# A change to a kernel

A Trainium2 kernel in raw Bass. Each change is traced through the code before it is run; then its result is given, and at the end why.

## The inputs

From the reference program:

~~~python
D_MODEL = 1024
BATCH = 1
SEQ = 512
DEPTH = 1
DEC_BATCH = 8
DEC_SEQ = 1
PAST_LEN = 1024
PAGE_SIZE = 128
MIX_WIDTH = D_MODEL
MLA_WIDTH = D_MODEL // 2
POOL_WIDTH = MIX_WIDTH - MLA_WIDTH
MLA_HEADS = 4
V_HEAD = MLA_WIDTH // MLA_HEADS
QK_NOPE = 128
QK_ROPE = 64
Q_LORA = 384
KV_LORA = 256
MLA_SCALE = (QK_NOPE + QK_ROPE) ** -0.5
Q_BLOCK = 128
POOL_WINDOWS = (2, 4, 8, 16)
POOL_GROUPS = len(POOL_WINDOWS)
POOL_GROUP_W = POOL_WIDTH // POOL_GROUPS
POOL_STATE = max(POOL_WINDOWS) - 1
N_MEM = 256
MEM_HEADS = 4
MEM_HEAD_DIM = D_MODEL // MEM_HEADS
MEM_SCALE = MEM_HEAD_DIM ** -0.5
D_FF = -(-8 * D_MODEL // (3 * 256)) * 256
IN_WIDTH = Q_LORA + KV_LORA + QK_ROPE + POOL_WIDTH
ROPE_THETA = 10000.0
EPS = 1e-6
kernel_name = "hymba_mla_pool_memxattn_step"
~~~

The reference program's inputs, by name, type and shape:

~~~text
x_prompt: float32 [1, 512, 1024]
x_sample: float32 [8, 1, 1024]
mem_prompt: float32 [1, 256, 1024]
cache_kv_latent: float32 [1, 80, 128, 256]
cache_k_rope: float32 [1, 80, 128, 64]
cache_pool: float32 [1, 8, 15, 512]
cache_mem_k: float32 [1, 8, 256, 4, 256]
cache_mem_v: float32 [1, 8, 256, 4, 256]
page_table: int32 [8, 8]
norm_mix: float32 [1, 1024]
w_in: float32 [1, 1024, 1216]
q_norm: float32 [1, 384]
w_uq: float32 [1, 384, 768]
kv_norm: float32 [1, 256]
w_uk: float32 [1, 256, 4, 128]
w_uv: float32 [1, 256, 4, 128]
w_pool: float32 [1, 4, 128, 128]
pool_scale: float32 [1, 512]
w_out: float32 [1, 1024, 1024]
norm_x: float32 [1, 1024]
mem_norm: float32 [1, 1024]
w_xq: float32 [1, 1024, 1024]
w_mk: float32 [1, 1024, 1024]
w_mv: float32 [1, 1024, 1024]
w_xo: float32 [1, 1024, 1024]
norm_ffn: float32 [1, 1024]
w_gate: float32 [1, 1024, 2816]
w_up: float32 [1, 1024, 2816]
w_down: float32 [1, 2816, 1024]
norm_final: float32 [1024]
~~~

## The kernel

This version passes the check below. Parts that the changes do not touch are left out, as marked.

~~~python
from contextlib import ExitStack
import numpy as np
import concourse.bass as bass
from concourse import mybir
F32 = mybir.dt.float32
F32R = mybir.dt.float32r
I32 = mybir.dt.int32
U32 = mybir.dt.uint32
ALU = mybir.AluOpType
ACT = mybir.ActivationFunctionType
AX = mybir.AxisListType.X
P = 128
D = 1024
KD = D // P
TP = 512
NB = 8
T = TP + NB
TH = T // 2
HALF = [(0, TH), (TH, T)]
PROMPT = [(0, TH), (TH, TP)]
NH = 4
QL, KVL, RP, PW = 384, 256, 64, 512
NOPE = 128
QH = NOPE + RP
# ... lines 25 to 33 left out
NST = 15
EPS = 1e-6
MLA_SCALE = float(QH) ** -0.5
MEM_SCALE = float(MD) ** -0.5
BIG = -3.0e38
G_MIX, G_X, G_FFN, G_FIN, G_MEM, G_PS, G_Q, G_KV = 0, 8, 16, 24, 32, 40, 44, 47
NG = 49
NC_CONST = 3 * P + 2 * T + 4 * 16 + 1 + NB
# ... lines 42 to 53 stand in the diff
S_MV = S_MK + KD
S_XQ = S_MV + KD
S_XO = S_XQ + KD
# ... lines 57 to 62 left out
        self.at = {k: n for n, k in enumerate(keys)}
# ... lines 64 to 68 left out
def bank_order():
    o = [("gain",), ("xs",)] + [("xt", c) for c in range(KD)] + [("cp",)] + [("wuk", h) for h in range(NH)]
    for m in range(10):
        o += [("in", m, f) for f in (0, 1)]
        if m == 1:
            o += [("ssq", "n1", f) for f in (0, 1)]
        if m == 3:
            o += [("rotk", f) for f in (0, 1)]
# ... lines 77 to 90 stand in the diff
        o += [("pt",) + us[n]]
        if n + 3 < len(us):
            o += [("s",) + us[n + 3]]
# ... lines 94 to 124 left out
    return o
def val_order():
    o = [("gT",), ("xs1",)] + [("x1", c) for c in range(KD)] + [("cpT",)]
# ... lines 128 to 141 stand in the diff
    o += [("negm",) + us[0], ("negm",) + us[1], ("rs",) + us[0]]
    for n in range(len(us)):
        o += [("rs",) + v for v in us[n + 1:n + 2]] + [("negm",) + v for v in us[n + 2:n + 3]]
# ... lines 145 to 162 left out
        if m in (5, 6):
            o += [("y", t, m - 5) for t in range(5)]
    o += [("ms", "nz"), ("z", 0), ("z", 1), ("yinv",)] + [("yout", t) for t in (0, 2, 4)]
# ... lines 166 to 184 stand in the diff
            o += [("pv", h - 1)]
    o += [("pv", NH - 1), ("ot",), ("uvs",)]
    for m in range(KD):
# ... lines 188 to 203 left out
ROOTS = ["n1", "nkv", "nq", "mem", "nx", "nf", "nz"]
# ... lines 205 to 215 left out
def build(nc, a, consts, outs):
    (y_p, y_s, o_kvp, o_krp, o_poolp, o_mk, o_mv, o_kvs, o_krs, o_pools) = outs
    BANK, VAL, SPLIT = Order(bank_order()), Order(val_order()), Order(split_order())
    ctx = ExitStack()
    with ctx:
        base = -(-nc.sbuf_base // 64) * 64
        RB = T * 4
# ... lines 223 to 228 left out
        def at(name, shape, dt, offset):
            return nc.alloc_sbuf_tensor_at(name, [P] + shape, dt, offset=offset)
# ... lines 231 to 236 left out
        ident = keep("ident", [P])
        perm = keep("perm", [P])
# ... lines 239 to 243 left out
        ones = keep("ones", [P])
# ... lines 245 to 249 left out
        acc = keep("acc", [T])
# ... lines 251 to 253 left out
        rq = keep("rq", [4 + NB])
        q_scale = keep("q_scale", [4])
        ident_r = at("ident_r", [P], F32R, o_tmp + 2560)
        mask_r = at("mask_r", [P], F32R, o_tmp + 3072)
        qls = keep("qls", [2, NB, NH])
# ... lines 259 to 271 left out
        a0 = take(16 * RB)
        A_hi = at("A_hi", [KD, T], F32R, a0)
        A_lo = at("A_lo", [KD, T], F32R, a0 + KD * RB)
# ... lines 275 to 279 left out
        cT = keep("cT", [2, T])
        kr = keep("kr", [T])
        cT_hi = keep("cT_hi", [2, TP], F32R)
        cT_lo = keep("cT_lo", [2, TP], F32R)
# ... lines 284 to 287 left out
        wukT = keep("wukT", [NH, KVL])
# ... lines 289 to 294 left out
        o_ring = take(20480)
        x_nat = at("x_nat", [5, D], F32, o_ring)
        up = at("up", [4, NST + T], F32, o_ring)
        ws1 = at("ws1", [NST + T], F32, o_ring + 8576)
        ws2 = at("ws2", [NST + T], F32, o_ring + 10720)
# ... lines 300 to 307 stand in the diff
        cq = at("cq", [3, T], F32, o_ol)
        qx = at("qx", [2, T], F32, o_ol)
        krx = at("krx", [T], F32, o_ol + 3 * RB)
        kn_hi = at("kn_hi", [NH, TP], F32R, b0)
        kn_lo = at("kn_lo", [NH, TP], F32R, b0 + 8192)
        qr = at("qr", [NH, T], F32R, b0 + 16384)
        o_b3 = b0 + 16384 + 4 * RB
        pm_hi = [A_hi[:, 4 + g, :] for g in range(4)]
        pm_lo = [A_lo[:, 4 + g, :] for g in range(4)]
# ... lines 317 to 325 stand in the diff
        q_by = q_diag[:, 0:NK * NB * G16].rearrange("p (x i h) -> p x i h", i=P // SQ, h=NH)
        place = keep("place", [P + SQ])
        o_pool = where["at"]
        cp_T = at("cp_T", [4, NB * NST], F32, o_pool)
        copies = at("copies", [P // SQ, P // SQ, SQ], F32, o_pool + TPP * RP * 4)
        CB, RPB = TPP * KVL * 4, TPP * RP * 4
# ... lines 332 to 339 left out
        S = at("S", [TPP, SQ], F32, o_s)
# ... lines 341 to 349 left out
        qs = at("qs", [NH, NB], F32, take(128))
# ... lines 351 to 395 left out
        def sem(name):
            return ctx.enter_context(nc.semaphore(name))
# ... lines 398 to 404 left out
        root = sem("root")
        sums = sem("sums")
        dve_step, act_step, gp_step = sem("dve_step"), sem("act_step"), sem("gp_step")
# ... lines 408 to 416 left out
        folded = sem("folded")
        q_zero = sem("q_zero")
        q_built = sem("q_built")
# ... lines 420 to 425 stand in the diff
        prob_scaled = sem("prob_scaled")
        pad_set = sem("pad_set")
        past_mixed = sem("past_mixed")
# ... lines 429 to 436 left out
        stored = sem("stored")
# ... lines 438 to 443 left out
        def gain(row):
            return gT[:, row:row + 1]
        def full(eng, key):
            n = BANK[key]
            eng.wait_ge(bank_full[n % RING], n // RING + 1)
            return ps[:, n % RING]
        own_frees = [0] * RING
        free_count = {}
        for n, key in enumerate(bank_order()):
# ... lines 453 to 455 left out
        def freed(eng, key):
            if key[0] in BY_LOW:
                eng.wait_ge(lo, SPLIT[key] + 1)
            elif key[0] in BY_VALUE:
                eng.wait_ge(val, VAL[BY_VALUE[key[0]](*key[1:])] + 1)
            elif key[0] == "sc":
                eng.wait_ge(part_set, key[1] + 1)
            else:
                eng.wait_ge(bank_free[BANK[key] % RING], free_count[key])
# ... lines 465 to 467 left out
        w_in, w_uq, w_uv = a["w_in"][0], a["w_uq"][0], a["w_uv"][0]
        def columns(w, c0, k0=0, k1=KD, n=P):
            return w[k0 * P:k1 * P, c0:c0 + n].rearrange("(k p) n -> p k n", p=P)
# ... lines 471 to 488 stand in the diff
            for m in range(KD):
                slot(KD, P, [(0, P, columns(a[name][0], m * P))])
        for j in range(NF):
            for name in ("w_gate", "w_up"):
                slot(KD, P, [(0, P, columns(a[name][0], j * P))])
# ... lines 494 to 501 left out
        def used(eng, s):
# ... lines 503 to 511 left out
            elif s >= S_XO:
                full(eng, ("xo", s - S_XO, 1))
            elif s >= S_XQ:
                full(eng, ("xq", s - S_XQ, 1))
            elif s >= S_MK:
# ... lines 517 to 523 stand in the diff
                full(eng, ("in", s - S_IN, 1))
        def pieces(s):
            n = slots[s][0] * slots[s][1]
            return [(0, n // 2), (n // 2, n)]
        def w(s, k, c0=0, n=P):
            o = k * slots[s][1] + c0
            return whi[:, s % SPL, o:o + n], wlo[:, s % SPL, o:o + n]
# ... lines 531 to 542 left out
        def _(sp):
# ... lines 544 to 565 left out
            sp.dma_start(wuk_raw[:, :, :], a["w_uk"][0].rearrange("(k p) h n -> p k (h n)", p=P)).then_inc(wuk_in, 16)
            sp.dma_start(cp_nat[0:NB * NST, :], a["cache_pool"][0].rearrange("b t c -> (b t) c")).then_inc(cp_in, 16)
# ... lines 568 to 570 left out
            for i in range(NPG):
                rows = slice(i * P // NPG, (i + 1) * P // NPG)
                sp.dma_start(page_ids[rows, :], a["page_table"][:, i:i + 1].rearrange("b o -> o b")
                             .to_broadcast([P // NPG, NB]), allow_slow_non_contiguous=True).then_inc(ids_in, 16)
            sp.dma_start(o_pools[0, :, 0:NST - 1, :], a["cache_pool"][0, :, 1:NST, :]).then_inc(stored, 16)
# ... lines 576 to 590 left out
            for s in range(S_XO + 2, NSLOT):
                load_w(s)
                if s == S_DOWN + 6:
                    full(sp, ("u", NF - 1, 1))
                    sp.dma_start(g_row[:, :], a["norm_final"].rearrange("(o d) -> o d", o=1).to_broadcast([P, D])).then_inc(g_row_in, 16)
# ... lines 596 to 598 left out
            sp.wait_ge(stored, 16 * 7)
# ... lines 600 to 602 left out
        def _(gp):
            steps, done = [0], [0]
            def step(ins):
                steps[0] += 1
                ins.then_inc(gp_step, 1)
                gp.wait_ge(gp_step, steps[0])
            gp.memset(ones[:, :], 1.0).then_inc(ones_set, 1)
            gp.wait_ge(ones_set, 1)
            def squares(norm, src, chunks, at_):
                prev = {"n1": None, "nkv": "n1", "nq": "nkv", "nx": "nq", "nf": "nx"}[norm]
                for c in range(chunks):
                    for f in (0, 1):
                        if norm == "n1":
                            gp.wait_ge(val, VAL["x1", c] + 1 if f == 0 else VAL["xs1",] + 1)
                        else:
                            gp.wait_ge(val, VAL[src, c, f] + 1)
                        if c == 0 and prev:
                            full(gp, ("ssq", prev) if prev == "nq" else ("ssq", prev, f))
                        c0, c1 = HALF[f]
                        x = at_(c)[:, c0:c1]
                        if c == 0:
                            step(gp.tensor_tensor(acc[:, c0:c1], x, x, ALU.mult))
                        else:
                            step(gp.tensor_tensor(sq[:, :], x, x, ALU.mult))
                            ins = gp.tensor_tensor(acc[:, c0:c1], acc[:, c0:c1], sq[:, :], ALU.add)
                            if c == chunks - 1:
                                ins.then_inc(sums, 1)
                                done[0] += 1
                                gp.wait_ge(sums, done[0])
                            else:
                                step(ins)
            squares("n1", "x1", KD, lambda c: xT[:, c, :])
            full(gp, ("in", 0, 0))
            gp.memset(up[:, :, 0:NST], 0.0).then_inc(pads_set, 1)
            gp.wait_ge(pads_set, 1)
            gp.memset(kl[RP:P, 0, :].bitcast(F32), 0.0).then_inc(pads_set, 1)
            gp.memset(kl[0:RP, 1, :].bitcast(F32), 0.0).then_inc(pads_set, 1)
            gp.wait_ge(pads_set, 3)
            gp.memset(q_diag[:, :], 0.0).then_inc(q_zero, 1)
            gp.wait_ge(q_zero, 1)
# ... lines 643 to 649 stand in the diff
                             ALU.mult, ALU.add).then_inc(rows_known, 1)
            gp.wait_ge(rows_known, 1)
            for n, g in enumerate((3, 2, 1, 0)):
                gp.wait_ge(val, VAL["up", g, 1] + 1)
                if n:
                    gp.wait_ge(val, VAL["pm", g + 1] + 1)
                src = up[:, g, :]
                width = NST + T
                for lvl in range(g + 1):
                    d = 1 << lvl
                    dst = (ws1, ws2)[(g - lvl) % 2]
                    ins = gp.tensor_tensor(dst[:, 2 * d - 1:width], src[:, 2 * d - 1:width], src[:, d - 1:width - d], ALU.add)
                    if lvl == g:
                        ins.then_inc(winsum, 1)
                        gp.wait_ge(winsum, n + 1)
# ... lines 665 to 670 stand in the diff
                if b == 0:
                    full(gp, ("qd",))
                    gp.wait_ge(own_set, 2)
                    gp.wait_ge(val, VAL["sprod",] + 1)
# ... lines 675 to 681 stand in the diff
                    n = src.shape[1]
                    gp.indirect_dma_start(dst.rearrange("p j r -> p (j r)") , None, src[:, :],
                                          bass.IndirectOffsetOnAxis(row_ids[:, :][:, b:b + 1], 0)).then_inc(c_in[b], 16)
            full(gp, ("sc", NB - 1))
            gp.memset(P_pad[:, :], 0.0).then_inc(pad_set, 1)
            squares("nx", "xo1", KD, lambda c: xT[:, c, :])
            for k in (0, 1):
                full(gp, ("qb", NB - 1, k))
            gp.memset(Pv_pad[:, :], 0.0).then_inc(vpad_set, 1)
            squares("nf", "xo2", KD, lambda c: xT[:, c, :])
        @block.scalar
        def _(act):
            splits = [0]
            def split_w(s):
                if s >= NSLOT:
                    return
                act.wait_ge(w_loaded[s % RAW], landed[s])
                if s >= SPL:
                    used(act, s - SPL)
                for c0, c1 in pieces(s):
                    act.activation(whi[:, s % SPL, c0:c1], wraw[:, s % RAW, c0:c1], ACT.Copy).then_inc(w_hi, 1)
            def high(key, dst, src, scale=1.0):
                assert SPLIT[key] == splits[0], key
                splits[0] += 1
                act.activation(dst, src, ACT.Copy, scale=scale).then_inc(hi, 1)
            def after(key):
                act.wait_ge(val, VAL[key] + 1)
            def stage(key, dst, src):
                frees(act.activation(dst, src, ACT.Copy), key)
            def roots(norm, t):
                after(("ms", norm) if norm in ("mem", "nq") else ("ms", norm, 1))
                act.activation(t, t, ACT.Sqrt).then_inc(root, 1)
# ... lines 714 to 726 left out
            act.activation(copies[:, :, :, :], ident[:, :].rearrange("p (k x) -> p k x", x=SQ).unsqueeze(2)
                           .to_broadcast([P, P // SQ, P // SQ, SQ]), ACT.Copy).then_inc(copies_made, 1)
            act.activation(ident_r[:, :], ident[:, :], ACT.Copy).then_inc(mask_made, 1)
            act.activation(mask_r[:, :], mask[:, :], ACT.Copy, scale=1e-8).then_inc(mask_made, 1)
            def gained(m):
                for f, (c0, c1) in enumerate(HALF):
                    after(("cq", m, f))
                    high(("cq", m, f), cqg_hi[:, m, c0:c1], cq[:, m, c0:c1], gain(G_Q + m))
            def pooled(g):
                after(("pm", g))
                high(("pm", g), pm_hi[g], pm[:, :])
            for m in range(10):
# ... lines 739 to 805 stand in the diff
                h, i = us[n]
                b = full(act, ("s", h, i))
                after(("negm", h, i))
                frees(act.activation(prob[i][:, :], b[:, 0:(i + 1) * P], ACT.Exp, bias=stat[:, 1, i:i + 1],
                                     scale=q_scale[:, i:i + 1], accum_out=stat[:, 2, i:i + 1]), ("s", h, i))
# ... lines 811 to 848 left out
            act.activation(srow[0:SQ, 8:9], srow[0:SQ, 7:8], ACT.Exp, bias=srow[0:SQ, 5:6], scale=MLA_SCALE).then_inc(s_exp, 1)
# ... lines 850 to 942 left out
            for m in range(KD):
                for part in range(3):
                    split_w(S_DOWN + 3 * m + part + 2)
                if m == 4:
                    act.activation(y_first[0:1, :], ones[0:1, 0:1], ACT.Sqrt).then_inc(root_ready, 1)
# ... lines 948 to 955 left out
            act.activation(y_rstd[:, :], y_rstd[:, :], ACT.Sqrt).then_inc(root, 1)
# ... lines 957 to 963 left out
        def _(dve):
            steps, splits, vals = [0], [0], [0]
            def step(ins):
                steps[0] += 1
                ins.then_inc(dve_step, 1)
                dve.wait_ge(dve_step, steps[0])
            def value(key, ins):
                assert VAL[key] == vals[0], key
                vals[0] += 1
                ins.then_inc(val, 1)
# ... lines 974 to 983 left out
            def low(key, dst, src, high, g=None):
                assert SPLIT[key] == splits[0], key
                splits[0] += 1
                dve.wait_ge(hi, SPLIT[key] + 1)
                rest(dst, src, high, g).then_inc(lo, 1)
            def split_w(s):
                if s >= NSLOT:
                    return
                for i, (c0, c1) in enumerate(pieces(s)):
                    dve.wait_ge(w_hi, 2 * s + i + 1)
                    rest(wlo[:, s % SPL, c0:c1], wraw[:, s % RAW, c0:c1], whi[:, s % SPL, c0:c1]).then_inc(w_lo, 1)
            def inverse_rms(norm, width, dst):
                for f, (c0, c1) in enumerate(HALF):
                    b = full(dve, ("ssq", norm, f))
                    value(("ms", norm, f), dve.tensor_scalar(dst[:, c0:c1], b[:, 0:TH], 1.0 / width, EPS, ALU.mult, ALU.add))
                dve.wait_ge(root, ROOTS.index(norm) + 1)
# ... lines 1000 to 1014 left out
            dve.tensor_reduce(fold[:, :], ident[:, :].rearrange("p (g x) -> p x g", x=SQ), AX, ALU.add).then_inc(fold_set, 1)
            ins = dve.tensor_copy(gT[:, 0:NG], full(dve, ("gain",))[:, 0:NG])
# ... lines 1017 to 1043 left out
            def evicted(m):
                key = IN_TILES[m]
                for f, (c0, c1) in enumerate(HALF):
                    if key[0] == "cq":
                        dst = cq[:, key[1], c0:c1]
                    elif key[0] == "ckv":
                        dst = cT[:, key[1], c0:c1]
                    elif key[0] == "krx":
                        dst = krx[:, c0:c1]
                    else:
                        dst = up[:, key[1], NST + c0:NST + c1]
                    scaled(("in", m, f), dst, rstd, f, in_value(m, f))
            def gained(m):
                for f, (c0, c1) in enumerate(HALF):
                    low(("cq", m, f), cqg_lo[:, m, c0:c1], cq[:, m, c0:c1], cqg_hi[:, m, c0:c1], gain(G_Q + m))
            def pooled(g, n):
                win = WINDOWS[g]
                x, ws = up[:, g, NST:NST + T], ws1[:, NST:NST + T]
                dve.wait_ge(winsum, n + 1)
                settle()
                own(("up", g, 1))
                step(dve.scalar_tensor_tensor(pm[:, 0:TP], ws[:, 0:TP], 1.0 / win, x[:, 0:TP], ALU.mult, ALU.subtract))
                c = slice(0, win - 1)
                step(dve.tensor_tensor(ps_[:, 1:3, :].rearrange("p a b -> p (a b)")[:, c], ws[:, c], rcnt[:, g, c], ALU.mult))
                dve.tensor_tensor(pm[:, c], ps_[:, 1:3, :].rearrange("p a b -> p (a b)")[:, c], x[:, c], ALU.subtract)
                old = cp_T[:, g, :].rearrange("p (b t) -> p b t", b=NB)[:, :, NST - win + 1:NST]
                step(dve.tensor_reduce(ps_[:, 0, :], old, AX, ALU.add))
                step(dve.tensor_tensor(ps_[:, 0, :], ps_[:, 0, :], x[:, TP:T], ALU.add))
                value(("pm", g), dve.scalar_tensor_tensor(pm[:, TP:T], ps_[:, 0, :], 1.0 / win, x[:, TP:T], ALU.mult, ALU.subtract))
                low(("pm", g), pm_lo[g], pm[:, :], pm_hi[g])
            for m in range(10):
                split_w(S_IN + m + 2)
# ... lines 1076 to 1084 stand in the diff
                    dve.wait_ge(pads_set, 3)
                    for f, (c0, c1) in enumerate(PROMPT):
# ... lines 1087 to 1098 stand in the diff
                        for r in (0, 1):
                            value(("c", r, f), dve.scalar_tensor_tensor(cT[:, r, c0:c1], cT[:, r, c0:c1], gain(G_KV + r),
                                                                        rstd_kv[:, c0:c1], ALU.mult, ALU.mult))
# ... lines 1102 to 1131 stand in the diff
                    rope(qx[:, g, :], qx[:, g, :], ("rotq", g, f), f, ("qr", g, f))
                own(("qr", g, 1))
                for h in (0, 1):
                    dve.tensor_tensor(qrs[0:RP, :, 2 * g + h], qx[RP * h:RP * h + RP, g, TP:T], rq[RP * h:RP * h + RP, 4:4 + NB],
                                      ALU.mult).then_inc(qrs_set, 1)
                for f, (c0, c1) in enumerate(PROMPT):
# ... lines 1138 to 1148 stand in the diff
            dve.wait_ge(qrs_set, NH)
            def over_heads(x):
                return x.unsqueeze(2).to_broadcast([P, NB, NH])
            dve.tensor_tensor(cols[:, 0], qls[:, 0], over_heads(cT[:, 0, TP:T]), ALU.mult)
            dve.tensor_tensor(cols[:, 1], qls[:, 1], over_heads(cT[:, 1, TP:T]), ALU.mult)
            step(dve.tensor_tensor(cols[:, 2], qrs[:, :, :], over_heads(kr[:, TP:T]), ALU.mult))
            step(dve.tensor_tensor(cols[:, 0], cols[:, 0], cols[:, 1], ALU.add))
            value(("sprod",), dve.tensor_tensor(cols[:, 0], cols[:, 0], cols[:, 2], ALU.add))
            for r in (0, 1):
                dve.tensor_copy(own_c[:, r], over_heads(cT[:, r, TP:T])).then_inc(own_set, 1)
            dve.wait_ge(q_zero, 2)
# ... lines 1160 to 1167 stand in the diff
                h, i = us[n]
                b = full(dve, ("s", h, i))
                settle()
                step(dve.reduce_max(stat[:, 0, i:i + 1], b[:, 0:(i + 1) * P], AX))
                value(("negm", h, i), dve.tensor_scalar(stat[:, 1, i:i + 1], stat[:, 0, i:i + 1], q_scale[:, i:i + 1], -1.0,
                                                        ALU.mult, ALU.mult))
            def normalise(n):
# ... lines 1175 to 1178 left out
                else:
                    step(dve.reciprocal(stat[:, 3, i:i + 1], stat[:, 2, i:i + 1]))
                    value(("rs", h, i), dve.tensor_scalar(prob[i][:, :], prob[i][:, :], stat[:, 3, i:i + 1], None, ALU.mult))
            def attended(h):
                dve.wait_ge(pv_done, h + 1)
                low(("pv", h), A_lo[:, h, 0:TP], accO, A_hi[:, h, 0:TP])
# ... lines 1185 to 1191 stand in the diff
                if n + 2 < len(us):
                    maxes(n + 2)
                b = full(dve, ("pt", h, i))
                low(("pt", h, i), PT_lo[i][:, :, :], b[:, 0:(i + 1) * P].rearrange("p (j q) -> p j q", j=i + 1), PT_hi[i][:, :, :])
# ... lines 1196 to 1260 left out
            for m in range(KD):
# ... lines 1262 to 1266 left out
                if m == 1:
                    dve.wait_ge(mem_sq, 2)
                    value(("ms", "mem"), dve.tensor_scalar(mem_ss[:, 2:4], mem_ss[:, 0:2], 1.0 / D, EPS, ALU.mult, ALU.add))
                    dve.wait_ge(root, ROOTS.index("mem") + 1)
# ... lines 1271 to 1290 left out
            for m in range(KD):
# ... lines 1292 to 1297 left out
                dve.tensor_copy(qcs[:, m, :], tmp[:, 2 * (m % 2) + 1, TH - NB:TH]).then_inc(qcs_set, 1)
# ... lines 1299 to 1392 left out
            value(("ms", "nz"), dve.tensor_scalar(y_rstd[:, :], y_rstd[:, :], 1.0 / D, EPS, ALU.mult, ALU.add))
# ... lines 1394 to 1398 left out
            dve.wait_ge(root, ROOTS.index("nz") + 1)
# ... lines 1400 to 1406 left out
        def _(pe):
            uses, order = [0], bank_order()
            def out(key):
                n = BANK[key]
                assert n == uses[0], key
                uses[0] += 1
                if n >= RING:
                    freed(pe, order[n - RING])
                return ps[:, n % RING]
            def filled(ins, key):
                ins.then_inc(bank_full[BANK[key] % RING], 1)
            def after(key):
                pe.wait_ge(val, VAL[key] + 1)
            def split(key):
                pe.wait_ge(lo, SPLIT[key] + 1)
            def weights(s):
                pe.wait_ge(w_lo, 2 * (s + 1))
            def mm3(dst, left, right, first, last):
                pe.matmul(dst, left[0], right[0], start=first, stop=False)
                pe.matmul(dst, left[0], right[1], start=False, stop=False)
                return pe.matmul(dst, left[1], right[0], start=False, stop=last)
# ... lines 1428 to 1433 left out
            def sum_squares(norm, order):
                for f, (c0, c1) in enumerate(HALF):
                    pe.wait_ge(sums, 2 * order + f + 1)
# ... lines 1437 to 1465 left out
            for m in range(10):
# ... lines 1467 to 1471 left out
                if m == 3:
                    for f, (c0, c1) in enumerate(HALF):
                        after(("krx", f))
                        filled(pe.matmul(out(("rotk", f))[:, 0:TH], perm[:, :], krx[:, c0:c1], start=True, stop=True), ("rotk", f))
# ... lines 1476 to 1486 stand in the diff
                    for f, (c0, c1) in enumerate(HALF):
                        if p == 0 and i == 0:
# ... lines 1489 to 1549 stand in the diff
            pe.wait_ge(copies_made, 1)
            n = NB * NH
# ... lines 1552 to 1578 left out
            us = units()
# ... lines 1580 to 1822 left out
def constants():
    f = np.float32
    perm = np.zeros((P, P), f)
# ... lines 1826 to 1858 left out
~~~

## The check

Each version is built for the chip and then run in the instruction-level simulator with its race detector on. The run must end, and the outputs must be finite and agree with the reference within bounds. A version can fail by a data race, a semaphore race, a deadlock, NaN or inf, wrong values, a read of memory that it has not written, or a refusal by the build. The simulator fills memory that was never written with NaN and refuses most reads of bytes that still belong to an earlier tile.

## Change 1, to the kernel above

~~~diff
--- before.py
+++ after.py
@@ -42,12 +42,12 @@
 SQ = 32
 RAW, SPL = 2, 3
 RING = 7
-IN_TILES = [("ckv", 0), ("ckv", 1), ("krx",), ("cq", 0), ("cq", 1), ("cq", 2), ("up", 3), ("up", 2), ("up", 1), ("up", 0)]
+IN_TILES = [("ckv", 0), ("ckv", 1), ("krx",), ("up", 3), ("up", 2), ("up", 1), ("up", 0), ("cq", 0), ("cq", 1), ("cq", 2)]
 S_IN = 0
-S_UQ = S_IN + 10
-S_UK = S_UQ + 3
+S_UK = S_IN + 10
 S_POOL = S_UK + 1
-S_UV = S_POOL + 1
+S_UQ = S_POOL + 1
+S_UV = S_UQ + 3
 S_UVS = S_UV + 1
 S_OUT = S_UVS + 1
 S_MK = S_OUT + KD
@@ -77,14 +77,17 @@
         if m == 4:
             o += [("ssq", "nkv", f) for f in (0, 1)]
         if m == 7:
-            o += [("ssq", "nq")]
+            o += [("ct", t) for t in range(4)] + [("kt",), ("smp",)]
+        if m == 8:
+            o += [("us",), ("ut",)]
+    o += [("kn", h) for h in range(NH)]
+    o += [("py", g, f) for g in (3, 2, 1, 0) for f in (0, 1)]
     o += [("un", h, f) for h in range(NH) for f in (0, 1)]
     o += [("ur", p, f) for p in (0, 1) for f in (0, 1)]
-    o += [("kn", h) for h in range(NH)]
+    o += [("ssq", "nq")]
+    o += [("v", t) for t in range(4)]
     o += [("rotq", g, f) for g in (0, 1) for f in (0, 1)]
-    o += [("py", g, f) for g in (3, 2, 1, 0) for f in (0, 1)]
-    o += [("ct", t) for t in range(4)] + [("kt",), ("smp",), ("us",), ("ut",), ("qls",)]
-    o += [("v", t) for t in range(4)] + [("qd",)]
+    o += [("qls",), ("qd",)]
     us = units()
     o += [("s",) + u for u in us[0:3]] + [("snew",)]
     for n in range(len(us)):
@@ -128,14 +131,15 @@
     o += [("ms", "n1", f) for f in (0, 1)]
     o += [("ckv", r, f) for r in (0, 1) for f in (0, 1)]
     o += [("krx", f) for f in (0, 1)]
-    o += [("cq", m, f) for m in (0, 1) for f in (0, 1)]
+    o += [("up", g, f) for g in (3, 2) for f in (0, 1)]
     o += [("kr", f) for f in (0, 1)]
+    o += [("up", 1, f) for f in (0, 1)]
+    o += [("ms", "nkv", f) for f in (0, 1)] + [("c", r, f) for f in (0, 1) for r in (0, 1)]
+    o += [("pm", 3)] + [("up", 0, f) for f in (0, 1)] + [("pm", 2)]
+    o += [("cq", 0, f) for f in (0, 1)] + [("pm", 1)]
+    o += [("cq", 1, f) for f in (0, 1)] + [("pm", 0)]
     o += [("cq", 2, f) for f in (0, 1)]
-    o += [("ms", "nkv", f) for f in (0, 1)] + [("c", r, f) for f in (0, 1) for r in (0, 1)]
-    o += [("up", g, f) for g in (3, 2, 1) for f in (0, 1)]
-    o += [("ms", "nq"), ("rq",), ("pm", 3)]
-    o += [("up", 0, f) for f in (0, 1)] + [("pm", 2)]
-    o += [("qs", 0), ("pm", 1), ("qs", 1), ("pm", 0), ("qs", 2), ("qs", 3)]
+    o += [("ms", "nq"), ("rq",), ("qs",)]
     o += [("qr", p, f) for p in (0, 1) for f in (0, 1)]
     o += [("qls",), ("sprod",)]
     us = units()
@@ -166,19 +170,15 @@
     return o
 def split_order():
     o = [("x1", c) for c in range(KD)] + [("xs1",)]
-    o += [("cq", m, f) for m in (0, 1) for f in (0, 1)]
     o += [("kr", f) for f in (0, 1)]
-    o += [("cq", 2, f) for f in (0, 1)]
     o += [("c", r, f) for f in (0, 1) for r in (0, 1)]
-    o += [("pm", 3), ("pm", 2)]
-    for h in range(NH):
-        o += [("un", h, f) for f in (0, 1)]
-        if h < 2:
-            o += [("pm", 1 - h)]
+    o += [("pm", 3), ("pm", 2), ("pm", 1)] + [("cq", 0, f) for f in (0, 1)]
+    o += [("pm", 0)] + [("cq", m, f) for m in (1, 2) for f in (0, 1)]
     o += [("kn", h) for h in range(NH)]
+    o += [("py", g, f) for g in (3, 2, 1, 0) for f in (0, 1)]
+    o += [("un", h, f) for h in range(NH) for f in (0, 1)]
+    o += [("v", t) for t in range(4)]
     o += [("qr", g, f) for g in (0, 1) for f in (0, 1)]
-    o += [("py", g, f) for g in (3, 2, 1, 0) for f in (0, 1)]
-    o += [("v", t) for t in range(4)]
     for h, i in units():
         o += [("pt", h, i)]
         if i == 0 and h:
@@ -300,8 +300,6 @@
         pm = at("pm", [T], F32, o_ring + 12864)
         v_hi = at("v_hi", [4, PW], F32R, o_ring)
         v_lo = at("v_lo", [4, PW], F32R, o_ring + 8192)
-        us_nat = at("us_nat", [PW], F32, o_ring + 16384)
-        ut_nat = at("ut_nat", [PW], F32, o_ring + 18432)
         prob = [at(f"prob{i}", [(i + 1) * P], F32, o) for i, o in
                 enumerate((o_tmp + 1024, o_tmp + 1536, o_ring + 16384, o_ring + 17920))]
         o_ol = take(4 * RB)
@@ -317,9 +315,11 @@
         wuk_raw = at("wuk_raw", [2, NH * NOPE], F32, a0)
         gains = at("gains", [P], F32, a0 + 4096)
         cp_nat = at("cp_nat", [PW], F32, a0 + 4096 + 512)
-        c_nat = at("c_nat", [4, KVL], F32, o_b3)
-        kr_nat = at("kr_nat", [4, RP], F32, o_b3 + 4096)
-        smp_nat = at("smp_nat", [KVL + RP], F32, o_b3 + 5120)
+        c_nat = at("c_nat", [4, KVL], F32, a0 + KD * RB)
+        kr_nat = at("kr_nat", [4, RP], F32, a0 + KD * RB + 4096)
+        smp_nat = at("smp_nat", [KVL + RP], F32, a0 + KD * RB + 5120)
+        us_nat = at("us_nat", [PW], F32, a0)
+        ut_nat = at("ut_nat", [PW], F32, a0 + 2048)
         NK = (KVL + RP) // SQ
         G16 = (P // SQ) * NH
         q_diag = keep("q_diag", [NK * NB * G16 + G16])
@@ -420,6 +420,7 @@
         wuk_turned = sem("wuk_turned")
         mask_made = sem("mask_made")
         qrs_set = sem("qrs_set")
+        qs_raw = sem("qs_raw")
         copies_made = sem("copies_made")
         pv_done = sem("pv_done")
         inv_made = sem("inv_made")
@@ -471,18 +472,18 @@
         slots = []
         def slot(k, n, parts):
             slots.append((k, n, parts))
-        in_cols = [384, 512, None, 0, 128, 256, 1088, 960, 832, 704]
+        in_cols = [384, 512, None, 1088, 960, 832, 704, 0, 128, 256]
         for c0 in in_cols:
             if c0 is None:
                 r0 = QL + KVL
                 slot(KD, P, [(0, RP, columns(w_in, r0, n=RP)), (RP, RP, columns(w_in, r0, n=RP))])
             else:
                 slot(KD, P, [(0, P, columns(w_in, c0))])
+        slot(2, PW, [(0, PW, a["w_uk"][0].rearrange("(k p) h n -> p k (h n)", p=P))])
+        slot(4, P, [(0, P, a["w_pool"][0].rearrange("g c d -> c g d"))])
         for h0 in (0, 2):
             slot(KQ, 2 * P, [(P * i, P, columns(w_uq, (h0 + i) * QH, 0, KQ)) for i in (0, 1)])
         slot(KQ, 2 * P, [(RP * i, RP, columns(w_uq, i * QH + NOPE, 0, KQ, RP)) for i in range(NH)])
-        slot(2, PW, [(0, PW, a["w_uk"][0].rearrange("(k p) h n -> p k (h n)", p=P))])
-        slot(4, P, [(0, P, a["w_pool"][0].rearrange("g c d -> c g d"))])
         for _ in range(2):
             slot(2, PW, [(0, PW, w_uv.rearrange("(k p) h v -> p k (h v)", p=P))])
         for name in ("w_out", "w_mk", "w_mv", "w_xq", "w_xo"):
@@ -517,7 +518,7 @@
                 full(eng, ("mm", s - S_MK))
             elif s >= S_OUT:
                 full(eng, ("o", s - S_OUT, 1))
-            elif s >= S_UQ:
+            elif s >= S_UK:
                 full(eng, {S_UQ: ("un", 1, 1), S_UQ + 1: ("un", 3, 1), S_UQ + 2: ("ur", 1, 1), S_UK: ("kn", NH - 1),
                            S_POOL: ("py", 0, 1), S_UV: ("v", 3), S_UVS: ("uvs",)}[s])
             else:
@@ -643,7 +644,6 @@
             gp.memset(place[:, :], 0.0).then_inc(q_zero, 1)
             gp.wait_ge(q_zero, 2)
             squares("nkv", "ckv", 2, lambda c: cT[:, c, :])
-            squares("nq", "cq", 3, lambda c: cq[:, c, :])
             gp.wait_ge(ids_in, 16 * NPG)
             gp.wait_ge(rope_in, 16 * 3)
             gp.tensor_scalar(row_ids[:, :], page_ids[:, :], float(PAGE // TPP), row_in_page[:, 0:1],
@@ -665,6 +665,7 @@
                     else:
                         step(ins)
                     src = dst
+            squares("nq", "cq", 3, lambda c: cq[:, c, :])
             c_rows = a["cache_kv_latent"][0].rearrange("n (p j) r -> (n p) (j r)", j=TPP)
             r_rows = a["cache_k_rope"][0].rearrange("n (p j) r -> (n p) (j r)", j=TPP)
             for b in range(NB):
@@ -675,7 +676,7 @@
                 elif b == 2:
                     gp.wait_ge(lo, SPLIT["qr", 1, 1] + 1)
                 elif b == 3:
-                    gp.wait_ge(stored, 16 * 7)
+                    full(gp, ("in", 9, 1))
                 elif b == 5:
                     gp.wait_ge(pv_done, NH)
                 for dst, src in ((past_c[b], c_rows), (past_r[b], r_rows)):
@@ -739,67 +740,72 @@
                 split_w(S_IN + m + 2)
                 if m == 1:
                     roots("n1", rstd[:, :])
-                if m in (3, 4):
-                    gained(m - 3)
                 if m == 4:
                     for f, (c0, c1) in enumerate(PROMPT):
                         after(("kr", f))
                         high(("kr", f), kk[:, c0:c1], kr[:, c0:c1])
                 if m == 5:
-                    gained(2)
                     roots("nkv", rstd_kv[:, :])
                     for f, (c0, c1) in enumerate(PROMPT):
                         for r in (0, 1):
                             after(("c", r, f))
                             high(("c", r, f), cT_hi[:, r, c0:c1], cT[:, r, c0:c1])
+                    pooled(3)
+                if m == 6:
+                    pooled(2)
+                if m == 7:
+                    pooled(1)
                 if m == 8:
-                    roots("nq", rq[:, :])
-                    pooled(3)
+                    gained(0)
+                    for t in range(4):
+                        stage(("ct", t), c_nat[:, t, :], full(act, ("ct", t))[:, 0:KVL])
+                    stage(("kt",), kr_nat[:, :, :], full(act, ("kt",))[:, 0:4 * RP].rearrange("p (t r) -> p t r", t=4))
+                    stage(("smp",), smp_nat[0:NB, :], full(act, ("smp",))[0:NB, 0:KVL + RP])
+                    freed(act, ("ct", 3))
+                    act.dma_start(o_kvp[0, 0].rearrange("(t p) r -> p t r", p=P), c_nat[:, :, :]).then_inc(stored, 16)
+                    freed(act, ("kt",))
+                    act.dma_start(o_krp[0, 0].rearrange("(t p) r -> p t r", p=P), kr_nat[:, :, :]).then_inc(stored, 16)
+                    freed(act, ("smp",))
+                    act.dma_start(o_kvs[0].rearrange("b t r -> (b t) r"), smp_nat[0:NB, 0:KVL]).then_inc(stored, 16)
+                    act.dma_start(o_krs[0].rearrange("b t r -> (b t) r"), smp_nat[0:NB, KVL:KVL + RP]).then_inc(stored, 16)
+                    pooled(0)
                 if m == 9:
-                    pooled(2)
+                    gained(1)
+                    stage(("us",), us_nat[0:NB, :], full(act, ("us",))[0:NB, :])
+                    stage(("ut",), ut_nat[0:NST, :], full(act, ("ut",))[0:NST, :])
+                    freed(act, ("us",))
+                    act.dma_start(o_pools[0, :, NST - 1, :], us_nat[0:NB, :]).then_inc(stored, 16)
+                    freed(act, ("ut",))
+                    act.dma_start(o_poolp[0, 0], ut_nat[0:NST, :]).then_inc(stored, 16)
+            split_w(S_UQ)
+            gained(2)
             for h in range(NH):
-                if h % 2 == 0:
-                    split_w(S_UQ + h // 2 + 2)
+                high(("kn", h), kn_hi[:, h, :], full(act, ("kn", h)))
+            split_w(S_UQ + 1)
+            for g in (3, 2, 1, 0):
+                for f, (c0, c1) in enumerate(HALF):
+                    high(("py", g, f), A_hi[:, 4 + g, c0:c1], full(act, ("py", g, f))[:, 0:TH], gain(G_PS + g))
+            split_w(S_UQ + 2)
+            act.wait_ge(stored, 16 * 7)
+            for h in range(NH):
+                if h == 2:
+                    split_w(S_UV)
                 for f, (c0, c1) in enumerate(PROMPT):
                     high(("un", h, f), A_hi[:, h, c0:c1], full(act, ("un", h, f))[:, 0:c1 - c0])
-                if h < 2:
-                    pooled(1 - h)
-            split_w(S_POOL)
+            split_w(S_UVS)
+            act.wait_ge(sums, 2 * ROOTS.index("nq") + 2)
             for p in (0, 1):
                 for f, (c0, c1) in enumerate(HALF):
                     stage(("ur", p, f), qx[:, p, c0:c1], full(act, ("ur", p, f))[:, 0:TH])
-            split_w(S_UV)
-            for h in range(NH):
-                high(("kn", h), kn_hi[:, h, :], full(act, ("kn", h)))
-            split_w(S_UVS)
+            split_w(S_OUT)
+            roots("nq", rq[:, :])
+            for t in range(4):
+                high(("v", t), v_hi[:, t, :], full(act, ("v", t)))
             for g in (0, 1):
                 for f, (c0, c1) in enumerate(PROMPT):
                     after(("qr", g, f))
                     act.activation(qr[0:RP, 2 * g, c0:c1], qx[0:RP, g, c0:c1], ACT.Copy)
                     high(("qr", g, f), qr[RP:P, 2 * g + 1, c0:c1], qx[RP:P, g, c0:c1])
-            for g in (3, 2, 1, 0):
-                for f, (c0, c1) in enumerate(HALF):
-                    high(("py", g, f), A_hi[:, 4 + g, c0:c1], full(act, ("py", g, f))[:, 0:TH], gain(G_PS + g))
-            split_w(S_OUT)
-            for t in range(4):
-                stage(("ct", t), c_nat[:, t, :], full(act, ("ct", t))[:, 0:KVL])
-            stage(("kt",), kr_nat[:, :, :], full(act, ("kt",))[:, 0:4 * RP].rearrange("p (t r) -> p t r", t=4))
-            stage(("smp",), smp_nat[0:NB, :], full(act, ("smp",))[0:NB, 0:KVL + RP])
-            stage(("us",), us_nat[0:NB, :], full(act, ("us",))[0:NB, :])
-            stage(("ut",), ut_nat[0:NST, :], full(act, ("ut",))[0:NST, :])
-            freed(act, ("ct", 3))
-            act.dma_start(o_kvp[0, 0].rearrange("(t p) r -> p t r", p=P), c_nat[:, :, :]).then_inc(stored, 16)
-            freed(act, ("kt",))
-            act.dma_start(o_krp[0, 0].rearrange("(t p) r -> p t r", p=P), kr_nat[:, :, :]).then_inc(stored, 16)
-            freed(act, ("smp",))
-            act.dma_start(o_kvs[0].rearrange("b t r -> (b t) r"), smp_nat[0:NB, 0:KVL]).then_inc(stored, 16)
-            act.dma_start(o_krs[0].rearrange("b t r -> (b t) r"), smp_nat[0:NB, KVL:KVL + RP]).then_inc(stored, 16)
-            freed(act, ("us",))
-            act.dma_start(o_pools[0, :, NST - 1, :], us_nat[0:NB, :]).then_inc(stored, 16)
-            freed(act, ("ut",))
-            act.dma_start(o_poolp[0, 0], ut_nat[0:NST, :]).then_inc(stored, 16)
-            for t in range(4):
-                high(("v", t), v_hi[:, t, :], full(act, ("v", t)))
             split_w(S_OUT + 1)
             us = units()
             def exps(n):
@@ -1076,9 +1082,9 @@
                 if m == 1:
                     inverse_rms("n1", D, rstd)
                     evicted(0)
+                if m:
+                    evicted(m)
                 if m == 4:
-                    evicted(4)
-                    gained(1)
                     dve.wait_ge(rope_in, 48)
                     for f, (c0, c1) in enumerate(PROMPT):
                         rope(krx, kr, ("rotk", f), f, ("kr", f))
@@ -1087,12 +1093,7 @@
                         dve.wait_ge(hi, SPLIT["kr", f] + 1)
                         rest(kl[0:RP, 0, c0:c1], kr[0:RP, c0:c1], kk[0:RP, c0:c1])
                         low(("kr", f), kl[RP:P, 1, c0:c1], kr[RP:P, c0:c1], kk[RP:P, c0:c1])
-                elif m:
-                    evicted(m)
-                if m == 3:
-                    gained(0)
                 if m == 5:
-                    gained(2)
                     inverse_rms("nkv", KVL, rstd_kv)
                     settle()
                     for f, (c0, c1) in enumerate(HALF):
@@ -1102,30 +1103,43 @@
                     for f, (c0, c1) in enumerate(PROMPT):
                         for r in (0, 1):
                             low(("c", r, f), cT_lo[:, r, c0:c1], cT[:, r, c0:c1], cT_hi[:, r, c0:c1])
-                if m == 8:
-                    value(("ms", "nq"), dve.tensor_scalar(rq[:, :], full(dve, ("ssq", "nq"))[:, 0:4 + NB], 1.0 / QL, EPS, ALU.mult, ALU.add))
-                    dve.wait_ge(root, ROOTS.index("nq") + 1)
-                    step(dve.reciprocal(rq[:, :], rq[:, :]))
-                    value(("rq",), dve.tensor_scalar(q_scale[:, :], rq[:, 0:4], MLA_SCALE, None, ALU.mult))
                     pooled(3, 0)
+                if m in (6, 7, 8):
+                    if m == 8:
+                        gained(0)
+                    pooled(8 - m, m - 5)
                 if m == 9:
-                    pooled(2, 1)
+                    gained(1)
+            split_w(S_UQ)
+            gained(2)
             for h in range(NH):
-                if h % 2 == 0:
-                    split_w(S_UQ + h // 2 + 2)
+                low(("kn", h), kn_lo[:, h, :], full(dve, ("kn", h)), kn_hi[:, h, :])
+            split_w(S_UQ + 1)
+            for g in (3, 2, 1, 0):
+                for f, (c0, c1) in enumerate(HALF):
+                    low(("py", g, f), A_lo[:, 4 + g, c0:c1], full(dve, ("py", g, f))[:, 0:TH], A_hi[:, 4 + g, c0:c1],
+                        gain(G_PS + g))
+            split_w(S_UQ + 2)
+            dve.wait_ge(stored, 16 * 7)
+            for h in range(NH):
+                if h == 2:
+                    split_w(S_UV)
                 for f, (c0, c1) in enumerate(PROMPT):
                     b = full(dve, ("un", h, f))
                     if f:
                         dve.wait_ge(hi, SPLIT["un", h, f] + 1)
-                        value(("qs", h), dve.tensor_tensor(qs[:, h, :], b[:, TH - NB:TH], rq[:, 4:4 + NB], ALU.mult))
+                        dve.tensor_copy(qs[:, h, :], b[:, TH - NB:TH]).then_inc(qs_raw, 1)
                     low(("un", h, f), A_lo[:, h, c0:c1], b[:, 0:c1 - c0], A_hi[:, h, c0:c1])
-                if h < 2:
-                    pooled(1 - h, 2 + h)
-            split_w(S_POOL)
-            split_w(S_UV)
-            for h in range(NH):
-                low(("kn", h), kn_lo[:, h, :], full(dve, ("kn", h)), kn_hi[:, h, :])
             split_w(S_UVS)
+            split_w(S_OUT)
+            value(("ms", "nq"), dve.tensor_scalar(rq[:, :], full(dve, ("ssq", "nq"))[:, 0:4 + NB], 1.0 / QL, EPS, ALU.mult, ALU.add))
+            dve.wait_ge(root, ROOTS.index("nq") + 1)
+            step(dve.reciprocal(rq[:, :], rq[:, :]))
+            value(("rq",), dve.tensor_scalar(q_scale[:, :], rq[:, 0:4], MLA_SCALE, None, ALU.mult))
+            dve.wait_ge(qs_raw, NH)
+            value(("qs",), dve.tensor_tensor(qs[:, :, :], qs[:, :, :], rq[:, 4:4 + NB].unsqueeze(1).to_broadcast([P, NH, NB]), ALU.mult))
+            for t in range(4):
+                low(("v", t), v_lo[:, t, :], full(dve, ("v", t)), v_hi[:, t, :])
             for g in (0, 1):
                 for f in (0, 1):
                     freed(dve, ("ur", g, f))
@@ -1138,11 +1152,6 @@
                     dve.wait_ge(hi, SPLIT["qr", g, f] + 1)
                     rest(qr[RP:P, 2 * g, c0:c1], qx[0:RP, g, c0:c1], qr[0:RP, 2 * g, c0:c1])
                     low(("qr", g, f), qr[0:RP, 2 * g + 1, c0:c1], qx[RP:P, g, c0:c1], qr[RP:P, 2 * g + 1, c0:c1])
-            for g in (3, 2, 1, 0):
-                for f, (c0, c1) in enumerate(HALF):
-                    low(("py", g, f), A_lo[:, 4 + g, c0:c1], full(dve, ("py", g, f))[:, 0:TH], A_hi[:, 4 + g, c0:c1],
-                        gain(G_PS + g))
-            split_w(S_OUT)
             ins = dve.tensor_copy(qls[:, :, :, :], full(dve, ("qls",))[:, 0:2 * NH * NB].rearrange("p (r b h) -> p r b h", r=2, h=NH))
             value(("qls",), ins)
             own(("qls",))
@@ -1160,8 +1169,6 @@
             dve.wait_ge(fold_set, 1)
             dve.tensor_copy(place[:, SQ - NH:SQ - NH + P].rearrange("p (i x) -> p i x", x=SQ)[:, :, 0:NH],
                             fold[:, 0:G16].rearrange("p (i h) -> p i h", h=NH)).then_inc(fold_set, 1)
-            for t in range(4):
-                low(("v", t), v_lo[:, t, :], full(dve, ("v", t)), v_hi[:, t, :])
             split_w(S_OUT + 1)
             us = units()
             def maxes(n):
@@ -1185,7 +1192,6 @@
             maxes(0)
             maxes(1)
             normalise(0)
-            dve.wait_ge(stored, 16 * 7)
             for n, (h, i) in enumerate(us):
                 if n + 1 < len(us):
                     normalise(n + 1)
@@ -1476,11 +1482,44 @@
                 if m == 4:
                     sum_squares("nkv", 1)
                 if m == 7:
-                    b = out(("ssq", "nq"))
-                    pe.wait_ge(sums, 2 * 2 + 2)
+                    after(("c", 1, 1))
                     for t in range(4):
-                        pe.matmul(b[:, t:t + 1], acc[:, t * P:(t + 1) * P], ones[:, 0:1], start=True, stop=True)
-                    filled(pe.matmul(b[:, 4:4 + NB], ones[:, :], acc[:, TP:T], start=True, stop=True), ("ssq", "nq"))
+                        b = out(("ct", t))
+                        for r in (0, 1):
+                            ins = pe.transpose(b[:, r * P:(r + 1) * P], cT[:, r, t * P:(t + 1) * P], ident[:, :])
+                        filled(ins, ("ct", t))
+                    b = out(("kt",))
+                    for t in range(4):
+                        ins = pe.transpose(b[:, t * RP:(t + 1) * RP], kr[0:RP, t * P:(t + 1) * P], ident[0:RP, 0:RP])
+                    filled(ins, ("kt",))
+                    b = out(("smp",))
+                    for r in (0, 1):
+                        pe.transpose(b[0:NB, r * P:(r + 1) * P], cT[:, r, TP:T], ident[:, :])
+                    filled(pe.transpose(b[0:NB, KVL:KVL + RP], kr[0:RP, TP:T], ident[0:RP, 0:RP]), ("smp",))
+                if m == 8:
+                    after(("up", 0, 1))
+                    b = out(("us",))
+                    for g in range(4):
+                        ins = pe.transpose(b[0:NB, g * P:(g + 1) * P], up[:, g, NST + TP:NST + T], ident[:, :])
+                    filled(ins, ("us",))
+                    b = out(("ut",))
+                    for g in range(4):
+                        ins = pe.transpose(b[0:NST, g * P:(g + 1) * P], up[:, g, TP:NST + TP], ident[:, :])
+                    filled(ins, ("ut",))
+            weights(S_UK)
+            split(("c", 1, 1))
+            for h in range(NH):
+                b = out(("kn", h))
+                for r in (0, 1):
+                    ins = mm3(b, w(S_UK, r, h * P), (cT_hi[:, r, :], cT_lo[:, r, :]), r == 0, r == 1)
+                filled(ins, ("kn", h))
+            weights(S_POOL)
+            for g in (3, 2, 1, 0):
+                split(("pm", g))
+                for f, (c0, c1) in enumerate(HALF):
+                    key = ("py", g, f)
+                    ins = mm3(out(key)[:, 0:TH], w(S_POOL, g), (pm_hi[g][:, c0:c1], pm_lo[g][:, c0:c1]), True, True)
+                    filled(ins, key)
             for p, (s, key) in enumerate(((S_UQ, "un"), (S_UQ + 1, "un"), (S_UQ + 2, "ur"))):
                 weights(s)
                 for i in (0, 1):
@@ -1489,61 +1528,31 @@
                             split(("cq", 2, f))
                         ins = tile((key, 2 * p + i if p < 2 else i, f), s,
                                    [(cqg_hi[:, k, c0:c1], cqg_lo[:, k, c0:c1]) for k in range(KQ)], c0=i * P)
-            weights(S_UK)
-            split(("c", 1, 1))
-            for h in range(NH):
-                b = out(("kn", h))
-                for r in (0, 1):
-                    ins = mm3(b, w(S_UK, r, h * P), (cT_hi[:, r, :], cT_lo[:, r, :]), r == 0, r == 1)
-                filled(ins, ("kn", h))
-            for g in (0, 1):
-                for f, (c0, c1) in enumerate(HALF):
-                    freed(pe, ("ur", g, f))
-                    filled(pe.matmul(out(("rotq", g, f))[:, 0:TH], perm[:, :], qx[:, g, c0:c1], start=True, stop=True),
-                           ("rotq", g, f))
-            weights(S_POOL)
-            for g in (3, 2, 1, 0):
-                split(("pm", g))
-                for f, (c0, c1) in enumerate(HALF):
-                    key = ("py", g, f)
-                    ins = mm3(out(key)[:, 0:TH], w(S_POOL, g), (pm_hi[g][:, c0:c1], pm_lo[g][:, c0:c1]), True, True)
-                    filled(ins, key)
+            b = out(("ssq", "nq"))
+            pe.wait_ge(sums, 2 * 2 + 2)
             for t in range(4):
-                b = out(("ct", t))
-                for r in (0, 1):
-                    ins = pe.transpose(b[:, r * P:(r + 1) * P], cT[:, r, t * P:(t + 1) * P], ident[:, :])
-                filled(ins, ("ct", t))
-            b = out(("kt",))
-            for t in range(4):
-                ins = pe.transpose(b[:, t * RP:(t + 1) * RP], kr[0:RP, t * P:(t + 1) * P], ident[0:RP, 0:RP])
-            filled(ins, ("kt",))
-            b = out(("smp",))
-            for r in (0, 1):
-                pe.transpose(b[0:NB, r * P:(r + 1) * P], cT[:, r, TP:T], ident[:, :])
-            filled(pe.transpose(b[0:NB, KVL:KVL + RP], kr[0:RP, TP:T], ident[0:RP, 0:RP]), ("smp",))
-            b = out(("us",))
-            for g in range(4):
-                ins = pe.transpose(b[0:NB, g * P:(g + 1) * P], up[:, g, NST + TP:NST + T], ident[:, :])
-            filled(ins, ("us",))
-            b = out(("ut",))
-            for g in range(4):
-                ins = pe.transpose(b[0:NST, g * P:(g + 1) * P], up[:, g, TP:NST + TP], ident[:, :])
-            filled(ins, ("ut",))
-            b = out(("qls",))
-            for h in range(NH):
-                freed(pe, ("wuk", h))
-            after(("qs", NH - 1))
-            by_sample = b[:, 0:2 * NB * NH].rearrange("p (r b h) -> p r b h", r=2, h=NH)
-            for r in (0, 1):
-                for h in range(NH):
-                    ins = pe.matmul(by_sample[:, r, :, h], wukT[:, h, r * P:(r + 1) * P], qs[:, h, :], start=True, stop=True)
-            filled(ins, ("qls",))
+                pe.matmul(b[:, t:t + 1], acc[:, t * P:(t + 1) * P], ones[:, 0:1], start=True, stop=True)
+            filled(pe.matmul(b[:, 4:4 + NB], ones[:, :], acc[:, TP:T], start=True, stop=True), ("ssq", "nq"))
             weights(S_UV)
             for t in range(4):
                 b = out(("v", t))
                 for r in (0, 1):
                     ins = mm3(b, (cT_hi[:, r, t * P:(t + 1) * P], cT_lo[:, r, t * P:(t + 1) * P]), w(S_UV, r, 0, PW), r == 0, r == 1)
                 filled(ins, ("v", t))
+            for g in (0, 1):
+                for f, (c0, c1) in enumerate(HALF):
+                    freed(pe, ("ur", g, f))
+                    filled(pe.matmul(out(("rotq", g, f))[:, 0:TH], perm[:, :], qx[:, g, c0:c1], start=True, stop=True),
+                           ("rotq", g, f))
+            b = out(("qls",))
+            for h in range(NH):
+                freed(pe, ("wuk", h))
+            after(("qs",))
+            by_sample = b[:, 0:2 * NB * NH].rearrange("p (r b h) -> p r b h", r=2, h=NH)
+            for r in (0, 1):
+                for h in range(NH):
+                    ins = pe.matmul(by_sample[:, r, :, h], wukT[:, h, r * P:(r + 1) * P], qs[:, h, :], start=True, stop=True)
+            filled(ins, ("qls",))
             b = out(("qd",))
             after(("qls",))
             pe.wait_ge(qrs_set, NH)
~~~

### Trace

1. Inventory, in the diff's order.
   - `IN_TILES`, `S_*`: `up` tiles move before `cq`. S_UK=10, S_POOL=11, S_UQ=12..14, S_UV=15, S_UVS=16, S_OUT=17.
   - `bank_order`, val and `split_order`: new sequences, and one `("qs",)` replaces four.
   - Memory: `us_nat`/`ut_nat` move from the ring to a0 and a0+2048. `c_nat`, `kr_nat`, `smp_nat` move from o_b3 to A_lo's start.
   - New semaphore `qs_raw`; `in_cols`, slots and `used` are reordered.
   - gp: `squares("nq")` follows the window sums, and b==3 waits `("in",9,1)`.
   - ACT, DVE, PE: stores come during m=8 and 9; then kn, py, un, ur, ssq nq, v, rotq, qls.

2. Do slots match constants? The list is ten inputs, w_uk (10), w_pool (11), two q slots (12, 13), the rope slot (14), w_uv twice (15, 16). `in_cols` is 384, 512, None, 1088, 960, 832, 704, 0, 128, 256: ckv, krx, up 3..0, cq 0..2. Both agree.

3. Does PE meet its bank assertion? After in(7): ct0..3, kt, smp. After in(8): us, ut. After in(9): kn, py, un(0..3), ur, ssq nq, v, rotq, qls, qd. The code calls `out` in exactly that order.

4. DVE value order. m=3 up3; m=4 up2, then kr; m=5 up1, ms nkv, c, pm3; m=6 up0, pm2; m=7 cq0, pm1; m=8 cq1, pm0; m=9 cq2; later ms nq, rq, qs, qr. That is the new list. `pooled(8 - m, m - 5)` gives (2,1), (1,2), (0,3), agreeing with gp's n for g=2,1,0.

5. Split order. Both engines do kr, c, pm3, pm2, pm1, cq0, pm0, cq1, cq2, kn, py, un, v, qr. At m=8 both run `gained(0)` before `pooled(0...)`. The assertions hold.

6. Can the bank ring lock up? Number in(4,0) as 0, nkv 2 and 3, in5 4 and 5, in6 6 and 7, in7 8 and 9, ct 10..13, kt 14, smp 15, in8 16 and 17, us 18, ut 19, in9 20 and 21, kn 22..25. With RING=7, ct0 needs nkv1; ct1 and ct2 need in5; ct3 and kt need in6; smp needs in(7,0). DVE supplies these by m=7. in(8,1)=17 needs ct0, staged by ACT at m=8. Before that stage, apart from slot 10's load, ACT at m=8 needs only in(7,1) for `split_w(10)` and cq0's values. DVE at m=8 waits in8 for pm0, but ACT's `pooled(0)` comes after all six stages, so the suspected cycle is absent. us needs ct1, ut ct2, in9 ct3 and kt, kn0 smp, kn3 us, py's first ut; ACT stages us and ut after cq1, a DVE m=8 value.

7. The ring's tail, with un 0..7 and ur 8..11: ssq nq=12 needs un5, v0..v3 need un6, un7, ur0, ur1, and rotq needs ur2, ur3, ssq, v0. ACT stages all four ur before `roots("nq")`; DVE writes ms nq before its v lows. PE's sums wait is 2*2+2=6, supplied by gp after cq2. Nothing here waits on a later step of its own waiter.

8. Weight ring, SPL=3. `split_w(12)` uses in(9,1). `split_w(13)` needs kn3 and follows the kn highs. `split_w(14)` needs py(0,1) and follows py. `split_w(15)` needs un(1,1) and sits at h==2. `split_w(16)` needs un(3,1), after the loop. `split_w(17)` needs ur(1,1), after the ur stages. DVE calls them in the same order. PE's S_UV weights need w_lo 32, produced at h==2, ahead of v. The SP loader's middle lines are left out.

9. New staging bytes: is anything live in A? `us_nat` and `ut_nat` take A_hi bytes 0..4095. `wuk_raw` lay there, read by early PE transposes; ACT's `full(act, ("us",))` follows them in PE order, and the Trainium skill's tensor page has matmuls completing in program order. `c_nat` through `smp_nat` take 4096+1024+1280=6400 bytes of A_lo, under four rows (8320), so pm_lo rows 4..7 are clear.

10. Does A hold the input operand until in(9)? Before the change ACT wrote pm_hi[3] into A_hi row 7 at m=8 with in(9) still to issue, so A cannot be that operand. Neither can rows 0..3 hold cqg, which un reads while `A_hi[:, h]` is written. Exact lines for cqg are left out.

11. Overwrite of staging by un: ACT and DVE both execute `wait_ge(stored, 16 * 7)` first. Stores are one from SP plus kvp, krp, kvs, krs, pools, poolp: seven, 112. The full total is required, so partial DMA completions cannot satisfy it. SP's one is issued without any tie to un, so no hang.

12. Earlier `kn_hi`/`kn_lo` writes at b0: each follows full kn, hence all in matmuls. gp's past_c[3] formerly waited for staged stores in o_b3; those left that area, and `full(gp, ("in", 9, 1))` covers the remaining reader.

13. Ring reuse. v_hi covers `up`, v_lo covers ws1, ws2 and pm. PE's us and ut reads precede v. gp's window sums precede sums 6, which ACT waits for directly and DVE through ssq nq. ACT's pm reads are covered by DVE's hi waits. Early eviction of up3 at m=3 lands on x_nat, read only by transposes before in(0); it avoids pad columns 0..14, so the m=4 `pads_set` wait being later is harmless. kl still sits behind it.

14. qx over cq: gp's nq squares now finish late. `act.wait_ge(sums, 2 * ROOTS.index("nq") + 2)` is 6 and precedes the first ur stage. DVE's cq reads end with lo cq2, which PE awaited before un.

15. PE transposes at m=7 read cT and kr after `after(("c", 1, 1))`; kr is earlier in value order. At m=8, `after(("up", 0, 1))` covers all four groups. Pooled(3) at m=5 needs rcnt, behind the m=4 rope_in wait.

16. `qs`: DVE copies b[:, 252:260], samples 512..519, after ACT's hi on that bank, avoiding a PSUM collision. The copy precedes the low that frees the bank on a FIFO engine. `qs_raw` reaches 4; the product multiplies [P,4,8] by rq[:,4:12] broadcast over heads. `step` orders the reciprocal first, and PE waits on `("qs",)`. Per-head scaling is unchanged mathematically.

17. Weighing: every printed order, bank, slot and overlay closes. The riskiest new access is staging in A_hi/A_lo under un's writes; `act.wait_ge(stored, 16 * 7)` and its DVE twin close it. Residual risk lies in omitted aliases and SP's loader. The forecast is that the version should pass.

Verdict before the run: it passes the check (chance of passing: 82 in 100).

### Result

The version passed the check. It also gave the right result on a Trainium2 chip.

## Why change 1 passed

A near version failed with a data race:

~~~text
RaceCondition: Single-core race (core 0)
WRITE(qx_115) without proper synchronization with prior op READ(cq_114) which is Pool instruction #59, but this WRITE is only synchronized with Pool instructions through #58.
Prior Instruction I-669 :  PL TensorTensor wait:S[bank_full1]>=5 out=[dt.float32@acc_62_set:[[520, 128], [1, 260]]] in=[dt.float32@cq_114_set:[[1560, 128], [1, 260]], dt.float32@cq_114_set:[[1560, 128], [1, 260]]] op=AluOpType.mult  update:S[gp_step]++1
[cut]
~~~

From that version to this one:

~~~diff
--- before.py
+++ after.py
@@ -794,4 +794,5 @@
                     high(("un", h, f), A_hi[:, h, c0:c1], full(act, ("un", h, f))[:, 0:c1 - c0])
             split_w(S_UVS)
+            act.wait_ge(sums, 2 * ROOTS.index("nq") + 2)
             for p in (0, 1):
                 for f, (c0, c1) in enumerate(HALF):
~~~

The riskiest new access is ACT's `stage(("ur", p, f), qx[:, p, c0:c1], ...)`. `qx` and `cq` both start at `o_ol`, so its two rows overlay the first two rows of `cq`. Before the change, Pool's nq sums fed `roots("nq", rq[:, :])` at m=8, ahead of those stages. Now `squares("nq", "cq", 3, ...)` follows the window sums, and `("ssq", "nq")` follows `ur` on PE, so neither the bank wait for `ur` nor the later root orders Pool's reads.

`act.wait_ge(sums, 2 * ROOTS.index("nq") + 2)` does. `ROOTS.index("nq")` is 2, so it waits for 6. Each norm adds 2 in the order n1, nkv, nq, and the nq increments come on chunk 2, after `step` or a `sums` wait has completed every earlier Pool operation.

The near version lacks exactly this line. Its message names a write of `qx_115` against Pool instruction #59, a `TensorTensor` mult reading `cq_114` twice into `acc`: the chunk 0 form. The writer's own instruction is cut. The added wait is ACT's and stands directly before the `ur` stages, and DVE's later writes of `qx` already follow `("ssq", "nq")`, so the writer is an ACT `ur` stage. The rule comes from the code's overlay and the message: an overwrite needs a wait that covers every earlier reader on another engine. This version passed in the simulator and on the chip.

The trace in hindsight. The forecast was right. Step 14 decided it: it names `qx` over `cq`, the late nq squares, and the wait for 6 before the first `ur` stage.

Step 13's "v_hi covers `up`" is false: `up` has 4 × 535 × 4 = 8560 bytes and `v_hi` 8192, so `v_lo` takes the last 368. The PE, Pool and value orders cited there still precede both writes.

Step 17 ranked the staging under `un` as riskiest. The near run shows a real race at the `qx` overlay instead; removing the staging waits was not run.

Step 10 inferred the input operand's place, and step 12 the purpose of the old `stored` wait, from left-out aliases. Step 8 left SP's loader open. The pass shows only that none of these hides a fault in this version; it does not show what the old wait was for.

To carry over. When a reorder moves a reader on one engine later, list every buffer that overlays what it reads, and check that each writer there waits for that reader's last completion. A root or bank wait that once implied it may now come after the write.
